# A change to a kernel

A Trainium2 kernel in Tile for eight cores. Each change is traced through the code before it is run; then its result is given, and at the end why.

## The inputs

From the reference program:

~~~python
D_MODEL = 2048
BATCH = 1
SEQ = 256
DEPTH = 2
GRID_W = 64
CTX_LEN = 256
GLA_HEADS = 4
GLA_DK = 256
GLA_DV = 256
GLA_KEY_W = GLA_HEADS * GLA_DK
GLA_VAL_W = GLA_HEADS * GLA_DV
GLA_GATE_RANK = 16
GLA_TAU = 16.0
GLA_CHUNK = 64
CONV_W = D_MODEL // 2
CONV_K = 3
POOL_W = D_MODEL
POOL_WINDOWS = (2, 4, 8, 16)
POOL_GROUP = POOL_W // len(POOL_WINDOWS)
E_SIZES = (GLA_KEY_W, GLA_VAL_W, GLA_GATE_RANK, GLA_GATE_RANK, GLA_KEY_W, GLA_VAL_W,
           CONV_W, CONV_W, CONV_W, CONV_W)
E_IN = sum(E_SIZES)
E_STATE_COLS = GLA_KEY_W + GLA_VAL_W + 2 * GLA_GATE_RANK
E_MIX = GLA_VAL_W + CONV_W
O_IN = 2 * POOL_W
LN_EPS = 1e-5
kernel_name = 'hybrid_gla_shortconv_pool_deepnorm_prefix'
_drawn_inputs = setup_float32
def setup_float32(seed: int = 0) -> dict:
    key = jax.random.key(0)
    ks = jax.random.split(key, 20)
    ne = (DEPTH + 1) // 2
    no = DEPTH // 2
    beta = (8.0 * DEPTH) ** -0.25
    def nrm(k, shape, s):
        return jax.random.normal(k, shape, jnp.float32) * s
    return {
        'x': nrm(ks[0], (BATCH, SEQ, D_MODEL), 1.0),
        'c': nrm(ks[1], (BATCH, D_MODEL), 1.0),
        'ctx': nrm(ks[2], (BATCH, CTX_LEN, D_MODEL), 1.0),
        'c_ctx': nrm(ks[3], (D_MODEL,), 1.0),
        'w_ada': nrm(ks[4], (DEPTH, D_MODEL, 3 * D_MODEL), 0.5 * D_MODEL ** -0.5),
        'b_ada': nrm(ks[5], (DEPTH, 3 * D_MODEL), 0.02),
        'ln_g': 1.0 + nrm(ks[6], (DEPTH, D_MODEL), 0.02),
        'ln_b': nrm(ks[7], (DEPTH, D_MODEL), 0.02),
        'w_in_e': nrm(ks[8], (ne, D_MODEL, E_IN), D_MODEL ** -0.5),
        'w_gate_f': nrm(ks[9], (ne, GLA_GATE_RANK, GLA_KEY_W), GLA_GATE_RANK ** -0.5),
        'b_gate_f': nrm(ks[10], (ne, GLA_KEY_W), 0.1),
        'w_gate_b': nrm(ks[11], (ne, GLA_GATE_RANK, GLA_KEY_W), GLA_GATE_RANK ** -0.5),
        'b_gate_b': nrm(ks[12], (ne, GLA_KEY_W), 0.1),
        'gla_norm_w': 1.0 + nrm(ks[13], (ne, GLA_DV), 0.02),
        'conv_w': nrm(ks[14], (ne, CONV_K, CONV_W), CONV_K ** -0.5),
        'w_out_e': nrm(ks[15], (ne, E_MIX, D_MODEL), beta * E_MIX ** -0.5),
        'w_in_o': nrm(ks[16], (no, D_MODEL, O_IN), D_MODEL ** -0.5),
        'w_pool': nrm(ks[17], (no, len(POOL_WINDOWS), POOL_GROUP, POOL_GROUP), POOL_GROUP ** -0.5),
        'pool_scale': 1.0 + nrm(ks[18], (no, POOL_W), 0.02),
        'w_out_o': nrm(ks[19], (no, POOL_W, D_MODEL), beta * POOL_W ** -0.5),
    }
def setup_float32(seed=0):
    import zlib
    import numpy as np
    out = dict(_drawn_inputs(seed))
    spreads = {}
    factors = {'ctx': 6.51,
     'c_ctx': 8.0,
     'b_ada': 6.833,
     'w_gate_f': 8.0,
     'b_gate_f': 8.0,
     'w_gate_b': 8.0,
     'b_gate_b': 8.0,
     'gla_norm_w': 48.163,
     'pool_scale': 49.293}
    for name, (base, spread) in spreads.items():
        noise = np.random.default_rng([zlib.crc32(name.encode()), seed]).standard_normal(out[name].shape)
        drawn = base * np.exp(spread * noise) if base else spread * noise
        out[name] = jnp.asarray(drawn.astype(out[name].dtype))
    for name, factor in factors.items():
        out[name] = (out[name] * factor).astype(out[name].dtype)
    return out
def setup_inputs():
    return {k: jnp.asarray(v).astype(jnp.bfloat16) for k, v in setup_float32(0).items()}
~~~

## The kernel

This version passes the check below. Parts that the changes do not touch are left out, as marked.

~~~python
import numpy as np
import ml_dtypes
from concourse import mybir
import concourse.bass as bass
from concourse.libnrt import PhysicalAddress, get_dma_mask_from_physical, logical_to_physical_core_id
BF = mybir.dt.bfloat16
F32 = mybir.dt.float32
ACT = mybir.ActivationFunctionType
ALU = mybir.AluOpType
AX = mybir.AxisListType
D = 2048
L = 256
KT = 16
EPS = 1e-5
ALPHA = 4.0 ** 0.25
SMALL = (1, 2, 4, 8, 16)
BIG = (32, 64, 128)
WINDOWS = (2, 4, 8, 16)
def input_shard_spec():
    every = ("core_a", "core_b", "hbm")
    return {
        "x": (None, None, every),
# ... lines 23 to 47 left out
def pool_table():
    tab = np.zeros((4, 128, 12), np.float32)
    for n, w in enumerate(WINDOWS):
        for r in range(4):
            lo = min(max(r - w // 2, 0), 4)
            hi = min(max(r + w - w // 2, 0), 4)
            for a in range(2):
                for half in range(2):
                    q = 2 * a + half
                    tab[n, 64 * half:64 * half + 64, 4 * a + r] = float(lo <= q < hi) - (hi - lo) * float(q == r)
            tab[n, :, 8 + r] = 1.0 / (hi - lo)
    return tab
def phys_of(arm, rank):
    base = arm.logical - arm.logical % 8
    return logical_to_physical_core_id(base + rank, arm.node_id_4)
def send_args(arm, rank):
    phys = phys_of(arm, rank)
    pa = PhysicalAddress.from_phys(phys, node_id=arm.node_id_4)
    return dict(pid=pa.pnc, routing_id=pa.rid, dma_engine_mask=get_dma_mask_from_physical(arm.pa.phys, phys))
def arrivals(arm, rank):
    return bin(get_dma_mask_from_physical(phys_of(arm, rank), arm.pa.phys)).count("1")
def kernel(tc, ins, outs):
    nc = tc.nc
# ... lines 71 to 75 left out
    PE, DVE, POOL, SP, SC = (mybir.EngineType.PE, mybir.EngineType.DVE, mybir.EngineType.Pool, mybir.EngineType.SP,
                             mybir.EngineType.Activation)
    sp = nc.sync.partition_id()
    with tc.sbuf_pool(name="sbuf", bufs=1) as pool, tc.psum_pool(name="psum", bufs=1) as ps, tc.manual_schedule():
        def sb(shape, dt, name, **kw):
            return pool.tile(shape, dt, name=name, **kw)
        def bank(name, i):
            return ps.tile([128, 512], F32, name=name, tag=f"bank{i}")
        def bankb(name, i):
            return ps.tile([128, 1024], BF, name=name, tag=f"bank{i}")
        mm = nc.tensor.matmul
        def warm(n):
            if n:
                w = bank("warm", 7)
                for _ in range(n):
                    mm(w[:], lhsT=wrm[:, 0:128], rhs=wrm[:], start=True, stop=True)
# ... lines 92 to 96 left out
        AB = sb([128, 2, 4, 256], BF, "AB")
        QG = sb([128, 2, 256], BF, "QG")
        CD = sb([128, 2, 2, 256], BF, "CD")
# ... lines 100 to 108 left out
        gat = [sb([128, 8, 256], BF, f"gat{t}") for t in range(2)]
        wie = ins["w_in_e"][0]
        wA = sb([128, KT, 288], BF, "wA", tag="wA")
        shared = [t[:] for t in (*uTx, uTc, AB, QG, CD, ya_all, yb_all, o_recv, mod1, *t_all, st1_all, z_recv, *z_all, st2_all, *gat)]
        UX, UX1, UC, SAX, SAC, SB, SCD, SYA, SO, SYB, SM1, ST0, ST1, SST1, SZ, SZ0, SZ1, SSA, SSB, SGA, SGB = range(21)
        with tc.collective(replica_groups=group, shared_outs=shared, sems=21) as cc:
            S = cc.sems
            incs = {}
            def bcast(i, dst, src, pat):
                incs[i] = (cc.remote_dma_broadcast_einops(dst, src, remote_sem=S[i], repeat=pat), dst)
            def arrive(i):
                cc.wait_inc(S[i], incs[i][0], acquire=[incs[i][1]])
            def swap(sends, waits):
                for arm in tc.SwitchCoreId([POOL], n=128):
                    r = arm.logical % 8
                    for i, dst, src in sends:
                        cc.remote_dma(dst(r % 2), src(r % 2), remote_sem=S[i], **send_args(arm, r ^ 1))
                    for i, dst, *n in waits:
                        cc.wait_inc(S[i], arrivals(arm, r ^ 1) * (n[0] if n else 1), acquire=[dst(r % 2)])
            DEP = mybir.DependencyInfo(mybir.DependencyClass.Sync, mybir.DependencyReason.DATA)
            big = []
            def ld(out, in_, after=None, eng=None):
                i = (eng or nc.sync).dma_start(out=out, in_=in_)
                if after is not None:
                    for a in (after if isinstance(after, (list, tuple)) else [after]):
                        tc.add_manual_dep(i.ins, a.ins.name, DEP, reason="pace")
                return i
            def ldw(out, in_, after=None):
                deps = [big[-2]] if len(big) >= 2 else []
                if after is not None:
                    deps += after if isinstance(after, list) else [after]
                big.append(ld(out, in_, after=deps))
            rows_c = sb([32, 128], BF, "rows_c")
            rows_b = sb([12, 128], BF, "rows_b")
            rows_v = sb([64, 128], BF, "rows_v")
            ident = sb([128, 128], BF, "ident")
            xo = sb([128, 2, 256], BF, "xo")
            co = sb([128, 2, 256], BF, "co")
            wada0 = sb([128, 2, KT, 256], BF, "wada0", tag="w16a")
            wB = sb([128, KT, 256], BF, "wB", tag="w8b")
            def halves(dst, src, after=None):
                v = src.rearrange("(k p) n -> p k n", p=128)
                for hh in range(2):
                    ldw(dst[:, 8 * hh:8 * hh + 8, :], v[:, 8 * hh:8 * hh + 8, :], after=after)
                    after = None
            pre = sb([128, 1], F32, "pre")
            mhalf = sb([128, 4], F32, "mhalf")
            nc.vector.memset(mhalf[:], -0.5)
            for i, (nm, n) in enumerate((("ln_g", 16), ("ln_b", 16))):
                ld(rows_v[16 * i:16 * i + 16, :], ins[nm][0].rearrange("(k p) -> k p", p=128), eng=nc.gpsimd)
            ld(rows_v[32:33, :], ins["b_gate_f"][0:1, :], eng=nc.gpsimd)
            ld(rows_v[33:34, :], ins["b_gate_b"][0:1, :], eng=nc.gpsimd)
            ld(rows_v[34:35, :], ins["gla_norm_w"][0:1, :], eng=nc.gpsimd)
            ld(rows_v[35:38, :], ins["conv_w"][0, :, :], eng=nc.gpsimd)
            ld(rows_v[38:40, :], ins["pool_scale"][0, :].rearrange("(k p) -> k p", p=128), eng=nc.gpsimd)
            wg_bf = sb([64, 2, 128], BF, "wg_bf")
            nc.gpsimd.memset(wg_bf[:], 0.0)
            for q in range(2):
                ld(wg_bf[32 * q:32 * q + 16, 0, :], ins["w_gate_f"][0, :, :], eng=nc.gpsimd)
                ld(wg_bf[32 * q + 16:32 * q + 32, 1, :], ins["w_gate_b"][0, :, :], eng=nc.gpsimd)
            wv0 = [ins["w_ada"][0, :, bass.ds(a * D + sp * 256, 256)].rearrange("(k p) n -> p k n", p=128) for a in range(2)]
            def ld_ada(a, hh):
                big.append(ld(wada0[:, a, 8 * hh:8 * hh + 8, :], wv0[a][:, 8 * hh:8 * hh + 8, :]))
            ld(wA[:, :, 256:288], wie[:, 2048:2080].rearrange("(k p) n -> p k n", p=128), eng=nc.scalar)
            ld(xo[:], ins["x"][0].rearrange("(a p) d -> p a d", p=128), eng=nc.scalar)
            ld_ada(0, 0)
            ld(rows_c[0:16, :], ins["c"][0].rearrange("(k p) -> k p", p=128), eng=nc.scalar)
            ld(rows_c[16:32, :], ins["c_ctx"][:].rearrange("(k p) -> k p", p=128), eng=nc.scalar)
            ld(ident[:], ident_d[:], eng=nc.scalar)
            nc.scalar.activation(pre[:], mhalf[:, 0:1], ACT.Silu)
            ld_ada(0, 1)
            acp_id = nc.scalar.partition_id()
            acp = acp_id % 2
            for l in range(2):
                ld(rows_b[6 * l:6 * l + 6, :], ins["b_ada"][l].rearrange("(a n) -> a n", a=3)[:, bass.ds(acp_id * 256, 256)].rearrange("a (k p) -> a k p", p=128), eng=nc.scalar)
            ld_ada(1, 0)
            ld_ada(1, 1)
            lnr = sb([4, 256], BF, "lnr")
            for i, nm in enumerate(("ln_g", "ln_b")):
                ld(lnr[2 * i:2 * i + 2, :], ins[nm][:, bass.ds(acp_id * 256, 256)], eng=nc.scalar)
            tab = sb([128, 12], F32, "tab")
            ld(tab[:], tab_d[bass.ds(acp_id // 2, 1), :, :].rearrange("o p c -> p (o c)"), eng=nc.scalar)
            par = sp % 2
            hd = sp // 2
            wAv = wie[:, bass.ds(par * 1024 + hd * 256, 256)].rearrange("(k p) n -> p k n", p=128)
            big.append(ld(wA[:, 0:8, 0:256], wAv[:, 0:8, :]))
            big.append(ld(wA[:, 8:12, 0:256], wAv[:, 8:12, :]))
            wrm = sb([128, 512], BF, "wrm")
            nc.vector.memset(wrm[:], 0.0)
            ones_bf = sb([128, 128], BF, "ones_bf")
            nc.vector.memset(ones_bf[:], 1.0)
            ones_f = sb([128, 256], F32, "ones_f")
            nc.vector.memset(ones_f[:], 1.0)
            for g in gat:
                nc.vector.memset(g[:], 0.0)
# ... lines 204 to 210 left out
            def own_T(v, raw):
                for j in range(2):
                    for a_ in range(2):
                        nc.tensor.transpose(xTv[v][:, j, 128 * a_:128 * a_ + 128], raw[:, a_, 128 * j:128 * j + 128], ident[:])
# ... lines 215 to 220 left out
            ax = sb([128, 2, 256], F32, "ax")
            for a, hh in ((0, 0), (0, 1), (1, 0), (1, 1)):
                for j in range(2):
                    for k in range(8 * hh, 8 * hh + 8):
                        mm(mp[:, 4 * a + 2 * j:4 * a + 2 * j + 2], lhsT=wada0[:, a, k, 128 * j:128 * j + 128], rhs=sil[:, k, :], start=a == 0 and j == 0 and k == 0, stop=k == KT - 1, skip_group_check=True)
                if (a, hh) == (0, 0):
                    nc.tensor.transpose(tp[:, 32:44], rows_b[:, :], ident[0:12, 0:12])
                    nc.vector.tensor_copy(out=cb[:], in_=tp[:, 32:44])
                    ts_(out=cb[:, 2:4], in0=cb[:, 2:4], scalar1=1.0, scalar2=None, op0=ALU.add)
                    ts_(out=cb[:, 8:10], in0=cb[:, 8:10], scalar1=1.0, scalar2=None, op0=ALU.add)
            nc.tensor.transpose(tp[:, 64:104], rows_v[0:40, :], ident[0:40, 0:40])
            lnp = [bank("lnp", 6), bank("lnp", 5)]
            for i, q in enumerate((0, 2, 1, 3)):
                mm(lnp[i // 2][:, 256 * (i % 2):256 * (i % 2) + 256], lhsT=ident[0:4, q:q + 1].to_broadcast([4, 128]), rhs=lnr[:], start=True, stop=True)
            warm(5)
            ms = sb([128, 4, 2], F32, "ms")
            mev = tt_(out=ms[:], in0=mp[:, 0:8].rearrange("p (t v) -> p t v", v=2), in1=cb[:, 0:4].unsqueeze(2).to_broadcast([128, 4, 2]), op=ALU.add)
            uo = [sb([128, 2, 256], BF, f"uo{v}") for v in range(2)]
            for j in range(2):
                xev = ts_(out=uo[0][:, j, :], in0=xTv[0][:, j, :], scalar1=ms[:, 2 + j, 0:1], scalar2=ms[:, j, 0:1], op0=ALU.mult, op1=ALU.add)
                bcast((UX, UX1)[j], uTx[j][:], uo[0][:, j, :], "R p f -> S p R f")
            nc.scalar.activation(pre[:], mhalf[:, 0:1], ACT.Softplus)
# ... lines 243 to 253 left out
            fold = sb([128, 64], F32, "fold")
            tt_(out=fold[:], in0=ident[:, 0:64], in1=ident[:, 64:128], op=ALU.add)
            mgt = sb([128, 2, 256], BF, "mgt")
            tt_(out=mgt[:].rearrange("p a (r c) -> p (a r) c", c=64), in0=fold[:].unsqueeze(1).to_broadcast([128, 8, 64]),
# ... lines 258 to 260 left out
            arrive(UX1)
            wBv = wie[:, bass.ds(2080 + par * 1024 + hd * 256, 256)].rearrange("(k p) n -> p k n", p=128)
            big.append(ld(wA[:, 12:16, 0:256], wAv[:, 12:16, :], after=xev))
            ld(co[:], ins["ctx"][0].rearrange("(a p) d -> p a d", p=128), after=xev)
            for hh in range(2):
                big.append(ld(wB[:, 8 * hh:8 * hh + 8, :], wBv[:, 8 * hh:8 * hh + 8, :], after=xev))
            wCD = sb([128, 2, KT, 256], BF, "wCD", tag="w16a")
            nla = [sb([128, 2, 256], F32, f"nla{v}") for v in range(2)]
            rT = [sb([64, 256], BF, f"rT{v}") for v in range(2)]
            gx = sb([128, 514], F32, "gx")
# ... lines 271 to 275 left out
            pend = []
            def fill(n):
                for _ in range(min(n, len(pend))):
                    f = pend.pop(0)
                    f()
            def ux(v, k):
                return uTx[k % 2][:, k // 2, :] if v == 0 else uTc[:, k // 2, k % 2, :]
            KORD = (list(range(0, 12, 2)), list(range(1, 12, 2)), list(range(12, KT)))
            def proj_a(v):
                aps = [bank("ap", 4), bank("ap", 5)]
                for ks in KORD:
                    for t in range(2):
                        for k in ks:
                            pend.append(lambda t=t, k=k: mm(aps[t][:, 0:288], lhsT=ux(v, k)[:, 128 * t:128 * t + 128], rhs=wA[:, k, :], start=k == 0, stop=k == KT - 1, skip_group_check=True))
                return aps
            def evac_r(v, aps):
                for t in range(2):
                    nc.vector.tensor_copy(out=rtk[v][:, t, 0:32], in_=aps[t][:, 256:288])
                    tt_(out=rtk[v][:, t, 32:64], in0=aps[t][:, 256:288], in1=rtk[v][:, t, 0:32], op=ALU.subtract)
            def evac_ab(v, aps):
                for t in range(2):
                    i = nc.scalar.copy(AB[:, bass.ds(acp, 1), 2 * v + t, :], aps[t][:, 0:256].unsqueeze(1))
                return i
            def gate_r(v):
                rp = bankb("rp", 1)
                for t in range(2):
                    nc.tensor.transpose(rp[0:64, 128 * t:128 * t + 128], rtk[v][:, t, :], ident[:])
                nc.scalar.copy(rT[v][:], rp[0:64, 0:256])
            def gate_zmm(v):
                zp = bank("zp", (2, 1)[v])
                for d in range(2):
                    mm(zp[:, 256 * d:256 * d + 256], lhsT=wg_bf[:, d, :], rhs=rT[v][:], start=True, stop=True)
                return zp
            def gate_act_z(v, zp):
                for d in range(2):
                    i = nc.scalar.activation(nla[v][:, d, :], zp[:, 256 * d:256 * d + 256], ACT.Softplus, scale=-1.0, bias=nbg[:, d:d + 1])
                return i
            def gate_scan(v):
                t = (gx, gc)[v]
                for d in range(2):
                    nc.vector.tensor_tensor_scan(out=t[:, 257 * d + 1:257 * d + 257], data0=ones_f[:], data1=nla[v][:, d, :], initial=0.0, op0=ALU.mult, op1=ALU.add)
            gop = gx[:, 1:513]
            gref = gx[:].rearrange("p (d w) -> p d w", w=257)
            dfs = {}
            def level_diff(s, eng=None):
                sub = (eng or nc.vector).tensor_tensor
                nb = 128 // s
                df = sb([128, 2, 256], F32, f"df{s}", tag="df", bufs=8)
                opv = gop.rearrange("p (d b h s) -> p d b h s", d=2, b=nb, h=2)
                dfv = df[:].rearrange("p d (b h s) -> p d b h s", b=nb, h=2)
                ref = gref[:, :, s:257:2 * s].unsqueeze(3).to_broadcast([128, 2, nb, s])
                sub(out=dfv[:, :, :, 0, :], in0=ref, in1=opv[:, :, :, 0, :], op=ALU.subtract)
                sub(out=dfv[:, :, :, 1, :], in0=opv[:, :, :, 1, :], in1=ref, op=ALU.subtract)
                dfs[s] = df
            des = {}
            kdec = sb([128, 2, 256], BF, "kdec")
            qdec = sb([128, 2, 256], BF, "qdec")
            tots = sb([128, 2], F32, "tots")
            def level_exp(s):
                des[s] = sb([128, 2, 256], BF, f"de{s}", tag="de", bufs=8)
                nc.scalar.activation(des[s][:], dfs[s][:], ACT.Exp, scale=-1.0 / 16)
            def projT(w, name, i):
                o = bank(name, i)
                for hh in range(2):
                    for m in range(2):
                        for k in range(8 * hh, 8 * hh + 8):
                            pend.append(lambda m=m, k=k: mm(o[:, 256 * m:256 * m + 256], lhsT=w[:, k, 128 * m:128 * m + 128], rhs=ux(0, k), start=k == 0 and m == 0, stop=k == KT - 1, skip_group_check=True))
                return o
            kqk = sb([128, 3, 256], BF, "kqk")
            kcx = sb([128, 256], BF, "kcx")
            W = {}
            def level_mul(s, eng=None):
                mul = (eng or nc.vector).tensor_tensor
                nb = 128 // s
                w = sb([128, 2, 256], BF, f"wl{s}", tag="wl", bufs=8)
                wvw = w[:].rearrange("p d (b h s) -> p d b h s", b=nb, h=2)
                dev = des[s][:].rearrange("p d (b h s) -> p d b h s", b=nb, h=2)
                kv = kqk[:].rearrange("p d (b h s) -> p d b h s", b=nb, h=2)
                for h in range(2):
                    mul(out=wvw[:, :, :, h, :], in0=dev[:, :, :, h, :], in1=kv[:, h:h + 2, :, h, :], op=ALU.mult)
                W[s] = w
            cmb = sb([128, 11, 64], BF, "cmb")
            lev_ps = {}
            def score_mm(s):
                w = W[s]
                if s == 128:
                    mm(ab[:, 0, 128:256], lhsT=w[:, 0, 0:128], rhs=w[:, 0, 128:256], start=True, stop=True)
                    mm(ab[:, 1, 0:128], lhsT=w[:, 1, 128:256], rhs=w[:, 1, 0:128], start=True, stop=True)
                elif s == 64:
                    for t in range(2):
                        o = 128 * t
                        mm(ab[0:64, t, o + 64:o + 128], lhsT=w[:, 0, o:o + 64], rhs=w[:, 0, o + 64:o + 128], start=True, stop=True)
                        mm(ab[64:128, t, o:o + 64], lhsT=w[:, 1, o + 64:o + 128], rhs=w[:, 1, o:o + 64], start=True, stop=True)
                elif s == 32:
                    for t in range(2):
                        for h in range(2):
                            o, p0 = 128 * t + 64 * h, 64 * h
                            mm(ab[p0:p0 + 64, t, o:o + 64], lhsT=w[:, 0, o:o + 64], rhs=w[:, 0, o:o + 64], start=True, stop=True)
                    for t in range(2):
                        for h in range(2):
                            o, p0 = 128 * t + 64 * h, 64 * h
                            mm(ab[p0 + 32:p0 + 64, t, o:o + 32], lhsT=w[:, 1, o + 32:o + 64], rhs=w[:, 1, o:o + 32], start=True, stop=True)
                else:
                    n = SMALL[::-1].index(s)
                    c = bank("cps", 2 + n % 2)[:, 0:192].rearrange("p (a c) -> p a c", a=3)
                    lev_ps[s] = c
                    for t in range(2):
                        for b in range(4):
                            o = 128 * t + 32 * b
                            for d in range(2):
                                mm(c[32 * b:32 * b + 32, d, 32 * t:32 * t + 32], lhsT=w[:, d, o:o + 32], rhs=w[:, d, o:o + 32], start=True, stop=True)
                            if s == 16:
                                mm(c[32 * b:32 * b + 32, 2, 32 * t:32 * t + 32], lhsT=kqk[:, 0, o:o + 32], rhs=kqk[:, 1, o:o + 32], start=True, stop=True)
            def score_mask(s):
                n = SMALL[::-1].index(s)
                lo, hi = (0, 3) if n == 0 else (2 * n + 1, 2 * n + 3)
                tt_(out=cmb[:, lo:hi, :].rearrange("p a (t c) -> p a t c", t=2), in0=lev_ps[s][:, 0:hi - lo, :].rearrange("p a (t c) -> p a t c", t=2), in1=masks[:, lo:hi, :].unsqueeze(2).to_broadcast([128, hi - lo, 2, 32]), op=ALU.mult)
            def score_sum(s):
                n = SMALL[::-1].index(s)
                lo, hi = (0, 3) if n == 0 else (2 * n + 1, 2 * n + 3)
                for i in range(lo, hi):
                    mm(red[:, 0:64], lhsT=ident[:], rhs=cmb[:, i, :], start=i == 0, stop=i == 10, skip_group_check=True)
            a0 = proj_a(0)
            fill(24)
            own_T(1, co)
            for j in range(2):
                if j == 0:
                    nc.scalar.activation(uo[1][:, j, :], xTv[1][:, j, :], ACT.Identity, scale=ms[:, 2 + j, 1:2], bias=ms[:, j, 1:2])
                else:
                    ts_(out=uo[1][:, j, :], in0=xTv[1][:, j, :], scalar1=ms[:, 2 + j, 1:2], scalar2=ms[:, j, 1:2], op0=ALU.mult, op1=ALU.add)
            bcast(UC, uTc[:], uo[1][:], "R p j f -> S p R j f")
            fill(32)
            evac_r(0, a0)
            bp = projT(wB, "bp", 6)
            fill(6)
            gate_r(0)
            abev = evac_ab(0, a0)
            swap([(SAX, lambda p: AB[:, p, 0:2, :], lambda p: AB[:, p, 0:2, :])], [])
            arrive(UC)
            wCv = wie[:, bass.ds(5152 - par * 1024 + hd * 256, 256)].rearrange("(k p) n -> p k n", p=128)
            fill(3)
            z0 = gate_zmm(0)
            zev = gate_act_z(0, z0)
            ldw(wCD[:, 0, 0:8, :], wCv[:, 0:8, :], after=[abev, zev])
            gate_scan(0)
            nc.scalar.activation(pre[:], mhalf[:, 0:1], ACT.Exp)
            level_diff(128, nc.gpsimd)
            level_diff(32)
            fill(64)
            bsend = sb([128, 256], BF, "bsend")
            nc.vector.tensor_copy(out=bsend[:], in_=bp[:, bass.ds((1 - dvp) * 256, 256)])
            level_diff(16)
            bev = nc.scalar.copy(QG[:, bass.ds(acp, 1), :], bp[:, bass.ds(acp * 256, 256)].unsqueeze(1))
            ldw(wCD[:, 0, 8:16, :], wCv[:, 8:16, :], after=bev)
            masks = sb([128, 11, 32], BF, "masks")
            ld(masks[:], mask_d[:])
            halves(wCD[:, 1], wie[:, bass.ds(6176 + par * 1024 + hd * 256, 256)])
            swap([(SB, lambda p: QG[:, p, :], lambda p: bsend[:])], [(SAX, lambda p: AB[:, 1 - p, 0:2, :])])
            woe = sb([128, KT, 256], BF, "woe")
            halves(woe, ins["w_out_e"][0])
            wpl = sb([128, 4, 256], BF, "wpl")
            for h in range(2):
                half = par if h == 0 else (1 - par)
                ld(wpl[:, 2 * h:2 * h + 2, :],
                   ins["w_pool"][0, bass.ds(hd, 1), bass.ds(half * 256, 256), bass.ds(par * 256, 256)].rearrange("o (k p) n -> p (o k) n", p=128))
            wgt0 = sb([128, KT, 256], BF, "wgt0", tag="w8")
            halves(wgt0, ins["w_ada"][0, :, bass.ds(2 * D + sp * 256, 256)])
            level_exp(32)
            level_exp(16)
            a1 = proj_a(1)
            fill(2)
            kp = bankb("kp", 3)
            for t in range(2):
                nc.tensor.transpose(kp[:, 128 * t:128 * t + 128], AB[:, 0, t, bass.ds(pep * 128, 128)], ident[:])
            fill(15)
            nc.vector.tensor_copy(out=kqk[:, 0, :], in_=kp[:, 0:256])
            nc.vector.tensor_copy(out=kqk[:, 2, :], in_=kp[:, 0:256])
            level_diff(8)
            level_exp(8)
            swap([], [(SB, lambda p: QG[:, 1 - p, :])])
# ... lines 456 to 465 left out
            score_mm(32)
            fill(5)
            score_mm(16)
            level_mul(8)
            level_diff(2)
            level_exp(2)
            fill(5)
            level_diff(1)
            score_mm(8)
            fill(64)
            evac_r(1, a1)
            cp_bank = projT(wCD[:, 0], "cp", 6)
            fill(3)
            level_exp(1)
            level_exp(128)
# ... lines 481 to 484 left out
            score_mask(16)
            fill(3)
            z1 = gate_zmm(1)
            dp_bank = projT(wCD[:, 1], "dp", 4)
            score_sum(16)
            gate_act_z(1, z1)
            nc.scalar.activation(pre[:], mhalf[:, 0:1], ACT.Exp)
            level_mul(128, nc.gpsimd)
            swap([(SAC, lambda p: AB[:, p, 2:4, :], lambda p: AB[:, p, 2:4, :])], [])
            wada1s = sb([128, 2, KT, 256], BF, "wada1s")
            level_mul(4)
            score_mask(8)
            score_mm(4)
            fill(3)
            score_sum(8)
            level_mul(2)
            score_mask(4)
            score_mm(2)
            fill(3)
            score_sum(4)
            level_mul(1)
            score_mask(2)
            score_mm(1)
            fill(3)
            score_sum(2)
            level_mul(64, nc.gpsimd)
            swap([], [(SAC, lambda p: AB[:, 1 - p, 2:4, :])])
            wav = [ins["w_ada"][1, :, bass.ds(a * D + sp * 256, 256)].rearrange("(k p) n -> p k n", p=128) for a in range(2)]
            for a, hh in ((1, 0),):
                ldw(wada1s[:, a, 8 * hh:8 * hh + 8, :], wav[a][:, 8 * hh:8 * hh + 8, :])
            score_mask(1)
            score_mm(128)
            fill(3)
            score_sum(1)
            score_mm(64)
            gate_scan(1)
            ts_(out=tots[:, 0:1], in0=gc[:, 256:257], scalar1=-1.0 / 16, scalar2=None, op0=ALU.mult)
            nc.scalar.activation(kdec[:, 1, :], gc[:, 257:513], ACT.Exp, scale=-1.0 / 16)
            nc.scalar.activation(kdec[:, 0, :], gc[:, 1:257], ACT.Exp, scale=1.0 / 16, bias=tots[:, 0:1])
            fill(8)
            kc = bankb("kc", 5)
            for t in range(2):
                nc.tensor.transpose(kc[:, 128 * t:128 * t + 128], AB[:, 0, 2 + t, bass.ds(pep * 128, 128)], ident[:])
            fill(4)
            st = [sb([128, 256], BF, f"st{i}") for i in range(2)]
            def abq(off):
                f = abf[:]
                return f[:, 0:512].rearrange("p (t w) -> p t w", t=4)[:, off:4 - off:3 - 2 * off, :]
            nc.scalar.copy(st[0][:].rearrange("p (t i) -> p t i", t=2), abq(0))
            nc.scalar.copy(st[1][:].rearrange("p (t i) -> p t i", t=2), abq(1))
            nc.scalar.activation(qdec[:, 0, :], gx[:, 1:257], ACT.Exp, scale=-1.0 / 16)
            nc.scalar.activation(qdec[:, 1, :], gx[:, 257:513], ACT.Exp, scale=1.0 / 16, bias=tots[:, 1:2])
            nc.gpsimd.tensor_tensor(out=qdec[:], in0=qdec[:], in1=kqk[:, 1:2, :].to_broadcast([128, 2, 256]), op=ALU.mult)
            tt_(out=kdec[:], in0=kdec[:], in1=kc[:, 0:256].unsqueeze(1).to_broadcast([128, 2, 256]), op=ALU.mult)
            ktp = bankb("ktp", 1)
            for d in range(2):
                for a in range(2):
                    nc.tensor.transpose(ktp[:, 128 * (2 * d + a):128 * (2 * d + a) + 128], kdec[:, d, 128 * a:128 * a + 128], ident[:])
            kdT = sb([128, 4, 128], BF, "kdT")
            nc.vector.tensor_copy(out=kdT[:], in_=ktp[:, 0:512].rearrange("p (t c) -> p t c", t=4))
            std = st[0][:].rearrange("p (t w) -> p t w", t=2)
            for b in range(4):
                nc.vector.tensor_copy(out=std[32 * b:32 * b + 32, :, 32 * b:32 * b + 32], in_=red[32 * b:32 * b + 32, 0:64].rearrange("p (t c) -> p t c", t=2))
            fill(4)
            s0p = bank("s0p", 5)
            s0 = sb([128, 2, 256], BF, "s0")
            for d in range(2):
                for a in range(2):
                    mm(s0p[:, 256 * d:256 * d + 256], lhsT=kdT[:, 2 * d + a, :], rhs=AB[:, 1, 2 + a, :], start=a == 0, stop=a == 1)
            nc.scalar.copy(s0[:], s0p[:].rearrange("p (d n) -> p d n", d=2))
            op = [bank("op", 1), bank("op", 3)]
            for t in range(2):
                mm(op[t][:, 0:256], lhsT=st[1][:, 128 * (1 - t):128 * (1 - t) + 128], rhs=AB[:, 1, 1 - t, :], start=True, stop=False)
                mm(op[t][:, 0:256], lhsT=st[0][:, 128 * t:128 * t + 128], rhs=AB[:, 1, t, :], start=False, stop=False)
            fill(2)
            for t in range(2):
                for d in range(2):
                    mm(op[t][:, 0:256], lhsT=qdec[:, d, 128 * t:128 * t + 128], rhs=s0[:, d, :], start=False, stop=d == 1)
            os_ = [sb([128, 256], BF, f"os{t}", tag="ws", bufs=4) for t in range(2)]
            nc.scalar.copy(os_[0][:], op[0][:, 0:256])
            oev = nc.vector.tensor_copy(out=os_[1][:], in_=op[1][:, 0:256])
            swap([(SO, lambda p, t=t: o_recv[:, 256 * t:256 * t + 256], lambda p, t=t: os_[t][:]) for t in range(2)], [(SO, lambda p: o_recv[:], 2)])
            wio = [sb([128, KT, 256], BF, "wio0", tag="w8b"), sb([128, KT, 288], BF, "wio1", tag="wA")]
            wiov = [ins["w_in_o"][0, :, bass.ds(a * D + sp * 256, 256)].rearrange("(k p) n -> p k n", p=128) for a in range(2)]
            def ld_wio(a, hh, after=None):
                ldw(wio[a][:, 8 * hh:8 * hh + 8, 0:256], wiov[a][:, 8 * hh:8 * hh + 8, :], after=after)
            ldw(wada1s[:, 1, 8:16, :], wav[1][:, 8:16, :], after=oev)
            ldw(wada1s[:, 0, 0:8, :], wav[0][:, 0:8, :])
            fill(64)
            cds = sb([128, 2, 256], BF, "cds", tag="wl", bufs=8)
            def evac_cd(i, b_):
                if i == 0:
                    nc.scalar.copy(cds[:, i, :], b_[:, bass.ds((1 - acp) * 256, 256)])
                else:
                    nc.vector.tensor_copy(out=cds[:, i, :], in_=b_[:, bass.ds((1 - dvp) * 256, 256)])
                return nc.scalar.copy(CD[:, bass.ds(acp, 1), i, :], b_[:, bass.ds(acp * 256, 256)].unsqueeze(1))
            evac_cd(0, cp_bank)
            gbs = sb([128, 256], F32, "gbs", tag="de", bufs=8)
            nc.scalar.activation(gbs[:], QG[:, 1, :], ACT.Silu)
            gw = sb([128, 256], F32, "gw", tag="de", bufs=8)
            nc.scalar.mul(gw[:], gbs[:], cols[:, 34:35])
            ssq = sb([128, 2], F32, "ssq")
            o_sum = [sb([128, 256], F32, f"o_sum{t}", tag="de", bufs=8) for t in range(2)]
            o_sq = sb([128, 256], F32, "o_sq", tag="de", bufs=8)
            for t in range(2):
                tt_(out=o_sum[t][:], in0=op[t][:, 0:256], in1=o_recv[:, 256 * t:256 * t + 256], op=ALU.add)
                nc.scalar.activation(o_sq[:], o_sum[t][:], ACT.Square, accum_out=ssq[:, t:t + 1])
            cdev = evac_cd(1, dp_bank)
            ldw(wada1s[:, 0, 8:16, :], wav[0][:, 8:16, :], after=cdev)
            sv = sb([128, 2], F32, "sv")
            ts_(out=sv[:], in0=ssq[:], scalar1=1.0 / 256, scalar2=EPS, op0=ALU.mult, op1=ALU.add)
            rr = sb([128, 2], F32, "rr")
            nc.gpsimd.tensor_tensor(out=rr[:], in0=sv[:], in1=mhalf[:, 0:2], op=ALU.pow)
            swap([(SCD, lambda p: CD[:, p], lambda p: cds[:])], [])
            on = sb([128, 2, 128], BF, "on")
            otp = bankb("otp", 2)
            gp = bank("gp", 5)
            def gate0(j):
                for k in range(KT):
                    mm(gp[:, j:j + 1], lhsT=wgt0[:, k, 128 * j:128 * j + 128], rhs=sil[:, k, 0:1], start=j == 0 and k == 0, stop=k == KT - 1, skip_group_check=True)
            def mod_mm(a, j):
                for k in range(KT):
                    mm(gp[:, 2 + 2 * a + j:3 + 2 * a + j], lhsT=wada1s[:, a, k, 128 * j:128 * j + 128], rhs=sil[:, k, 0:1], start=False, stop=k == KT - 1, skip_group_check=True)
            warm(3)
            gate0(0)
            gate0(1)
            for t in range(2):
                ts_(out=on[:, t, :], in0=o_sum[t][:, bass.ds(dvp * 128, 128)], scalar1=rr[:, t:t + 1], scalar2=None, op0=ALU.mult)
                nc.tensor.transpose(otp[:, 128 * t:128 * t + 128], on[:, t, :], ident[:])
            swap([], [(SCD, lambda p: CD[:, 1 - p])])
            uc = sb([128, 4, 64], F32, "uc", tag="de", bufs=8)
            cv = sb([128, 4, 64], F32, "cv", tag="de", bufs=8)
            nc.gpsimd.tensor_tensor(out=uc[:].rearrange("p r c -> p (r c)"), in0=CD[:, 0, 0, :], in1=CD[:, 0, 1, :], op=ALU.mult)
            stt(out=cv[:].rearrange("p r c -> p (r c)"), in0=CD[:, 0, 0, :], scalar=cols[:, 36:37], in1=CD[:, 0, 1, :], op0=ALU.mult, op1=ALU.mult)
            yb = sb([128, 256], BF, "yb")
            yev = tt_(out=yb[:], in0=otp[:, 0:256], in1=gw[:], op=ALU.mult)
            bcast(SYB, yb_all[:], yb[:], "R p f -> S p R f")
            mod_mm(1, 0)
            mod_mm(1, 1)
            mod_mm(0, 0)
            mod_mm(0, 1)
            warm(6)
            gas = sb([128, 256], F32, "gas", tag="de", bufs=8)
            nc.scalar.activation(gas[:], CD[:, 1, 1, :], ACT.Silu)
            gab = sb([128, 256], F32, "gab", tag="de", bufs=8)
            nc.gpsimd.tensor_tensor(out=gab[:], in0=gas[:], in1=CD[:, 1, 0, :], op=ALU.mult)
            stt(out=cv[:, :, 1:64], in0=uc[:, :, 0:63], scalar=cols[:, 35:36], in1=cv[:, :, 1:64], op0=ALU.mult, op1=ALU.add)
            stt(out=cv[:, :, 0:63], in0=uc[:, :, 1:64], scalar=cols[:, 37:38], in1=cv[:, :, 0:63], op0=ALU.mult, op1=ALU.add)
            ya = sb([128, 256], BF, "ya")
            yaev = tt_(out=ya[:], in0=gab[:], in1=cv[:].rearrange("p r c -> p (r c)"), op=ALU.mult)
            bcast(SYA, ya_all[:], ya[:], "R p f -> S p R f")
            gt0 = sb([128, 2], F32, "gt0")
            tt_(out=gt0[:], in0=gp[:, 0:2], in1=cb[:, 4:6], op=ALU.add)
            m1s = sb([128, 4], F32, "m1s")
            tt_(out=m1s[:], in0=gp[:, 2:6], in1=cb[:, 6:10], op=ALU.add)
            bcast(SM1, mod1[:], m1s[:], "R p a -> S p R a")
            ld_wio(0, 0, yaev)
            ld_wio(0, 1)
            arrive(SYB)
            o0 = [bank("o0", 0), bank("o0", 4)]
            for j in range(2):
                for r in range(8):
                    mm(o0[j][:, 0:256], lhsT=woe[:, r, 128 * j:128 * j + 128], rhs=yb_all[:, r, :], start=r == 0, stop=False)
            arrive(SYA)
            gmo = sb([128, 2], F32, "gmo")
            tt_(out=gmo[:], in0=m1s[:, 2:4], in1=cols[:, bass.ds(dv * 2, 2)], op=ALU.mult)
            gg = sb([128, 2], F32, "gg")
            tt_(out=gg[:], in0=gt0[:], in1=gmo[:], op=ALU.mult)
            axg = sb([128, 2, 256], F32, "axg", tag="df", bufs=8)
            for j in range(2):
                nc.scalar.mul(axg[:, j, :], ax[:, j, :], gmo[:, j:j + 1])
            tm = [sb([128, 256], BF, f"tm{j}") for j in range(2)]
            tf = [sb([128, 256], F32, f"tf{j}", tag="df", bufs=8) for j in range(2)]
            tsq = [sb([128, 256], BF, f"tsq{j}") for j in range(2)]
            tb = [sb([128, 256], BF, f"tb{j}") for j in range(2)]
            for j in range(2):
                for r in range(8):
                    mm(o0[j][:, 0:256], lhsT=woe[:, 8 + r, 128 * j:128 * j + 128], rhs=ya_all[:, r, :], start=False, stop=r == 7)
                tmev = stt(out=tm[j][:], in0=o0[j][:, 0:256], scalar=gg[:, j:j + 1], in1=axg[:, j, :], op0=ALU.mult, op1=ALU.add)
                bcast(ST0 + j, t_all[j][:], tm[j][:], "R p f -> S p R f")
            arrive(SM1)
# ... lines 666 to 669 left out
            tt_(out=gm[:, :, :, 1], in0=mod1[:, :, 2:4], in1=lnbc, op=ALU.mult)
            tt_(out=gm[:, :, :, 1], in0=gm[:, :, :, 1], in1=mod1[:, :, 0:2], op=ALU.add)
            gmb = sb([128, KT, 2], BF, "gmb")
            nc.vector.tensor_copy(out=gmb[:], in_=gm[:].rearrange("p r j c -> p (r j) c"))
            for j in range(2):
                stt(out=tf[j][:], in0=o0[j][:, 0:256], scalar=gt0[:, j:j + 1], in1=ax[:, j, :], op0=ALU.mult, op1=ALU.add)
                nc.scalar.activation(tsq[j][:], tf[j][:], ACT.Square)
                if j == 0:
                    nc.scalar.copy(tb[j][:], tf[j][:])
                else:
                    nc.vector.tensor_copy(out=tb[j][:], in_=tf[j][:])
            cst = [sb([128, 2, 2], BF, f"cst{a}") for a in range(2)]
            csc = [sb([2, 256], BF, f"csc{a}") for a in range(2)]
            def colsum(a):
                csp = bank("csp", (2, 7)[a])
                for m in range(2):
                    for k in range(KT):
                        mm(csp[:, 2 * m:2 * m + 2], lhsT=wio[a][:, k, 128 * m:128 * m + 128], rhs=gmb[:, k, :], start=k == 0, stop=k == KT - 1)
                nc.vector.tensor_copy(out=cst[a][:], in_=csp[:, 0:4].rearrange("p (m c) -> p m c", c=2))
            def colsum_t(a):
                ctp = bankb("ctp", (5, 1)[a])
                for m in range(2):
                    nc.tensor.transpose(ctp[0:2, 128 * m:128 * m + 128], cst[a][:, m, :], ident[:])
                nc.vector.tensor_copy(out=csc[a][:], in_=ctp[0:2, 0:256])
# ... lines 694 to 711 left out
            wada1g = sb([128, 2, KT, 256], BF, "wada1g", tag="w16a")[:, 0]
            halves(wada1g, ins["w_ada"][1, :, bass.ds(2 * D + sp * 256, 256)])
            arrive(ST0)
            arrive(ST1)
            arrive(SST1)
            xp = [bank("xp", 1), bank("xp", 3)]
            def xp_mm(j, t):
                for r in range(8):
                    mm(xp[t][:, 0:256], lhsT=t_all[j][:, r, 128 * t:128 * t + 128], rhs=wio[0][:, 2 * r + j, :], start=j == 0 and r == 0, stop=False, skip_group_check=True)
            xp_mm(0, 0)
            xp_mm(0, 1)
            def moments(src, name, k):
                tot = sb([128, 4], F32, name + "tot")
                nc.vector.tensor_reduce(out=tot[:], in_=src[:].rearrange("p r f -> p f r"), axis=AX.X, op=ALU.add)
                m2 = sb([128, 2], F32, name + "m2")
                stt(out=m2[:], in0=tot[:, 0:2], scalar=-k / (float(D) * D), in1=tot[:, 0:2], op0=ALU.mult, op1=ALU.mult)
                nmu = sb([128, 2], F32, name + "nmu")
                ts_(out=nmu[:], in0=tot[:, 0:2], scalar1=-1.0 / D, scalar2=None, op0=ALU.mult)
                ve = sb([128, 2], F32, name + "ve")
                stt(out=ve[:], in0=tot[:, 2:4], scalar=k / D, in1=m2[:], op0=ALU.mult, op1=ALU.add)
                ts_(out=ve[:], in0=ve[:], scalar1=0.0, scalar2=EPS * k, op0=ALU.max, op1=ALU.add)
                rstd = sb([128, 2], F32, name + "rstd")
# ... lines 734 to 744 left out
            def gfill(n):
                for _ in range(min(n, len(gpend))):
                    m, j, r = gpend.pop(0)
                    mm(gtp[m][:, 0:256], lhsT=wio[1][:, 2 * r + j, 128 * m:128 * m + 128], rhs=t_all[j][:, r, :], start=j == 0 and r == 0, stop=False, skip_group_check=True)
                    if j == 1 and r == 7:
                        mm(gtp[m][:, 0:256], lhsT=csc[1][:, 128 * m:128 * m + 128], rhs=nmT[:], start=False, stop=True, skip_group_check=True)
# ... lines 751 to 789 left out
            def gate_act(j):
                gpre = sb([128, 256], F32, f"gpre{j}", tag="df", bufs=8)
                tt_(out=gpre[:], in0=gtp[j][:, 0:256], in1=rb1[:], op=ALU.mult)
                nc.scalar.activation(gpre[:], gpre[:], ACT.Silu)
                stt(out=gs[j][:].rearrange("p (r c) -> p r c", r=4), in0=gpre[:].rearrange("p (r c) -> p r c", r=4), scalar=cols[:, 38 + j:39 + j], in1=invb, op0=ALU.mult, op1=ALU.mult)
            def pool_out(j):
                tt_(out=zz[j][:], in0=pp[j][:, 0:256], in1=gs[j][:], op=ALU.mult)
                bcast(SZ0 + j, z_all[j][:], zz[j][:], "R p f -> S p R f")
# ... lines 798 to 812 left out
            def residual(t):
                stt(out=a1[t][:], in0=a1r[:, 256 * t:256 * t + 256], scalar=nmu1[:, t:t + 1], in1=lna[:, 0, :], op0=ALU.add, op1=ALU.mult)
                stt(out=a1[t][:], in0=a1[t][:], scalar=rs1[:, t:t + 1], in1=lna[:, 1, :], op0=ALU.mult, op1=ALU.add)
# ... lines 816 to 866 left out
~~~

## The check

Each version is built for the chip and then run in the instruction-level simulator with its race detector on. The run must end, and the outputs must be finite and agree with the reference within bounds. A version can fail by a data race, a semaphore race, a deadlock, NaN or inf, wrong values, a read of memory that it has not written, or a refusal by the build. The simulator fills memory that was never written with NaN and refuses most reads of bytes that still belong to an earlier tile. Tile gives a tile its slot at its first write; tiles of one tag take their slots in the order in which the code first writes them, while other ready work may be reordered; a deadlock over slots is found when the kernel is built.

## Change 1, to the kernel above

~~~diff
--- before.py
+++ after.py
@@ -133,8 +133,9 @@
                     for a in (after if isinstance(after, (list, tuple)) else [after]):
                         tc.add_manual_dep(i.ins, a.ins.name, DEP, reason="pace")
                 return i
+            lag = [2]
             def ldw(out, in_, after=None):
-                deps = [big[-2]] if len(big) >= 2 else []
+                deps = [big[-lag[0]]] if len(big) >= lag[0] else []
                 if after is not None:
                     deps += after if isinstance(after, list) else [after]
                 big.append(ld(out, in_, after=deps))
@@ -312,8 +313,10 @@
                 return i
             def gate_scan(v):
                 t = (gx, gc)[v]
+                i = []
                 for d in range(2):
-                    nc.vector.tensor_tensor_scan(out=t[:, 257 * d + 1:257 * d + 257], data0=ones_f[:], data1=nla[v][:, d, :], initial=0.0, op0=ALU.mult, op1=ALU.add)
+                    i.append(nc.vector.tensor_tensor_scan(out=t[:, 257 * d + 1:257 * d + 257], data0=ones_f[:], data1=nla[v][:, d, :], initial=0.0, op0=ALU.mult, op1=ALU.add))
+                return i[0]
             gop = gx[:, 1:513]
             gref = gx[:].rearrange("p (d w) -> p d w", w=257)
             dfs = {}
@@ -412,12 +415,12 @@
             abev = evac_ab(0, a0)
             swap([(SAX, lambda p: AB[:, p, 0:2, :], lambda p: AB[:, p, 0:2, :])], [])
             arrive(UC)
+            scev = gate_scan(0)
             wCv = wie[:, bass.ds(5152 - par * 1024 + hd * 256, 256)].rearrange("(k p) n -> p k n", p=128)
             fill(3)
             z0 = gate_zmm(0)
-            zev = gate_act_z(0, z0)
-            ldw(wCD[:, 0, 0:8, :], wCv[:, 0:8, :], after=[abev, zev])
-            gate_scan(0)
+            gate_act_z(0, z0)
+            ldw(wCD[:, 0, 0:8, :], wCv[:, 0:8, :], after=[abev, scev])
             nc.scalar.activation(pre[:], mhalf[:, 0:1], ACT.Exp)
             level_diff(128, nc.gpsimd)
             level_diff(32)
@@ -429,15 +432,11 @@
             ldw(wCD[:, 0, 8:16, :], wCv[:, 8:16, :], after=bev)
             masks = sb([128, 11, 32], BF, "masks")
             ld(masks[:], mask_d[:])
+            lag[0] = 3
             halves(wCD[:, 1], wie[:, bass.ds(6176 + par * 1024 + hd * 256, 256)])
             swap([(SB, lambda p: QG[:, p, :], lambda p: bsend[:])], [(SAX, lambda p: AB[:, 1 - p, 0:2, :])])
             woe = sb([128, KT, 256], BF, "woe")
             halves(woe, ins["w_out_e"][0])
-            wpl = sb([128, 4, 256], BF, "wpl")
-            for h in range(2):
-                half = par if h == 0 else (1 - par)
-                ld(wpl[:, 2 * h:2 * h + 2, :],
-                   ins["w_pool"][0, bass.ds(hd, 1), bass.ds(half * 256, 256), bass.ds(par * 256, 256)].rearrange("o (k p) n -> p (o k) n", p=128))
             wgt0 = sb([128, KT, 256], BF, "wgt0", tag="w8")
             halves(wgt0, ins["w_ada"][0, :, bass.ds(2 * D + sp * 256, 256)])
             level_exp(32)
@@ -510,7 +509,7 @@
             level_mul(64, nc.gpsimd)
             swap([], [(SAC, lambda p: AB[:, 1 - p, 2:4, :])])
             wav = [ins["w_ada"][1, :, bass.ds(a * D + sp * 256, 256)].rearrange("(k p) n -> p k n", p=128) for a in range(2)]
-            for a, hh in ((1, 0),):
+            for a, hh in ((1, 0), (1, 1)):
                 ldw(wada1s[:, a, 8 * hh:8 * hh + 8, :], wav[a][:, 8 * hh:8 * hh + 8, :])
             score_mask(1)
             score_mm(128)
@@ -525,7 +524,7 @@
             kc = bankb("kc", 5)
             for t in range(2):
                 nc.tensor.transpose(kc[:, 128 * t:128 * t + 128], AB[:, 0, 2 + t, bass.ds(pep * 128, 128)], ident[:])
-            fill(4)
+            fill(6)
             st = [sb([128, 256], BF, f"st{i}") for i in range(2)]
             def abq(off):
                 f = abf[:]
@@ -545,7 +544,7 @@
             std = st[0][:].rearrange("p (t w) -> p t w", t=2)
             for b in range(4):
                 nc.vector.tensor_copy(out=std[32 * b:32 * b + 32, :, 32 * b:32 * b + 32], in_=red[32 * b:32 * b + 32, 0:64].rearrange("p (t c) -> p t c", t=2))
-            fill(4)
+            fill(6)
             s0p = bank("s0p", 5)
             s0 = sb([128, 2, 256], BF, "s0")
             for d in range(2):
@@ -568,8 +567,8 @@
             wiov = [ins["w_in_o"][0, :, bass.ds(a * D + sp * 256, 256)].rearrange("(k p) n -> p k n", p=128) for a in range(2)]
             def ld_wio(a, hh, after=None):
                 ldw(wio[a][:, 8 * hh:8 * hh + 8, 0:256], wiov[a][:, 8 * hh:8 * hh + 8, :], after=after)
-            ldw(wada1s[:, 1, 8:16, :], wav[1][:, 8:16, :], after=oev)
-            ldw(wada1s[:, 0, 0:8, :], wav[0][:, 0:8, :])
+            ldw(wada1s[:, 0, 0:8, :], wav[0][:, 0:8, :], after=oev)
+            ldw(wada1s[:, 0, 8:16, :], wav[0][:, 8:16, :])
             fill(64)
             cds = sb([128, 2, 256], BF, "cds", tag="wl", bufs=8)
             def evac_cd(i, b_):
@@ -590,7 +589,6 @@
                 tt_(out=o_sum[t][:], in0=op[t][:, 0:256], in1=o_recv[:, 256 * t:256 * t + 256], op=ALU.add)
                 nc.scalar.activation(o_sq[:], o_sum[t][:], ACT.Square, accum_out=ssq[:, t:t + 1])
             cdev = evac_cd(1, dp_bank)
-            ldw(wada1s[:, 0, 8:16, :], wav[0][:, 8:16, :], after=cdev)
             sv = sb([128, 2], F32, "sv")
             ts_(out=sv[:], in0=ssq[:], scalar1=1.0 / 256, scalar2=EPS, op0=ALU.mult, op1=ALU.add)
             rr = sb([128, 2], F32, "rr")
@@ -623,7 +621,7 @@
             mod_mm(1, 1)
             mod_mm(0, 0)
             mod_mm(0, 1)
-            warm(6)
+            warm(5)
             gas = sb([128, 256], F32, "gas", tag="de", bufs=8)
             nc.scalar.activation(gas[:], CD[:, 1, 1, :], ACT.Silu)
             gab = sb([128, 256], F32, "gab", tag="de", bufs=8)
@@ -640,6 +638,12 @@
             bcast(SM1, mod1[:], m1s[:], "R p a -> S p R a")
             ld_wio(0, 0, yaev)
             ld_wio(0, 1)
+            lag[0] = 2
+            wpl = sb([128, 4, 256], BF, "wpl")
+            for h in range(2):
+                half = par if h == 0 else (1 - par)
+                ld(wpl[:, 2 * h:2 * h + 2, :],
+                   ins["w_pool"][0, bass.ds(hd, 1), bass.ds(half * 256, 256), bass.ds(par * 256, 256)].rearrange("o (k p) n -> p (o k) n", p=128))
             arrive(SYB)
             o0 = [bank("o0", 0), bank("o0", 4)]
             for j in range(2):
~~~

### Trace

1. Hunks in the diff's order.
   - `ldw`: the depth becomes `lag = [2]`, read as `big[-lag[0]]`. This affects manual DMA dependencies only.
   - `gate_scan`: collects its two scan instructions and returns `i[0]`. It reads `ones_f` and `nla[v]`, and writes `gx` or `gc`.
   - After `arrive(UC)`: `scev = gate_scan(0)` now stands before `gate_zmm(0)` and `gate_act_z(0, z0)`. The `wCD` load depends on `scev` instead of `zev`, and the old call is removed.
   - `lag[0] = 3` is set before the `wCD[:, 1]` halves, and the `wpl` tile and its two loads leave this place.
   - `wada1s` (1, 1) is loaded with (1, 0).
   - Two `fill(4)` calls become `fill(6)`.
   - The `wada1s` (0, 0) load takes `oev`, (0, 1) follows it, and the load after `cdev` goes.
   - `warm(6)` becomes `warm(5)` on bank 7.
   - After `ld_wio(0, 1)`: `lag[0] = 2`, then `wpl` and its loads.

2. Can `big[-lag[0]]` index out of range or point forward? `lag` is 2 or 3, and the guard is `len(big) >= lag[0]`. When the first `ldw` runs, `big` holds four `ld_ada` loads, two `wA` loads, the third `wA` load and two `wB` loads, nine in all. Index -3 names an earlier DMA on the same sync queue. A dependency on an earlier load of the same queue, which `tc.manual_schedule()` already keeps in order, cannot form a cycle here; the guard line closes this.

3. `gate_scan` returns `i[0]`, the scan for d = 0. `ld` takes `a.ins.name` of each item, as it did of `zev`. `after=[abev, scev]` is a list, so `deps += after` works. The operand has the same form as before.

4. Does the moved scan still read written bytes? `gate_scan(0)` runs `data1=nla[v][:, d, :]` with v = 0. Trip d = 0 reads `nla[0][:, 0, :]`, 256 fp32 values per partition, into `gx[:, 1:257]`. Trip d = 1 reads `nla[0][:, 1, :]` into `gx[:, 258:514]`. The tile comes from `nla = [sb([128, 2, 256], F32, f"nla{v}") for v in range(2)]`, which allocates and writes nothing.

5. Who writes `nla[0]`? The printed writer is in `gate_act_z`: `nc.scalar.activation(nla[v][:, d, :], zp[:, 256 * d:256 * d + 256], ACT.Softplus, ...)`. It is called with v = 0 once, in `gate_act_z(0, z0)`, which now follows `scev = gate_scan(0)`. Its input `zp` is produced by `gate_zmm(0)`, also after the scan. Before the change the order was `gate_zmm(0)`, `gate_act_z(0, z0)`, `gate_scan(0)`.

6. Could scheduling put the activation ahead of the scan anyway? Dependencies are taken from the traced order, so the scan is a read with no earlier writer, and the later activation becomes a write-after-read behind it. The semaphore therefore orders the Softplus after the scan. The pool is also under `tc.manual_schedule()`. No printed line gives an edge in the other direction.

7. Could an unprinted line fill `nla[0]` first? Lines 271 to 275 are left out after `gx` is made; `gc`, `rtk` and the like have to be made somewhere, but nothing printed calls for a memset of `nla`, whose full extent the Softplus covers. The printed code offers no earlier write. Even were such a fill there, the scan would integrate a constant in place of the gates and `gx` would be wrong.

8. Does that reach the outputs? `level_diff` reads `gop = gx[:, 1:513]`, `level_exp` turns the differences into decays, and `level_mul` multiplies them into the scores. `qdec` also reads `gx`. No later `gate_scan(0)` repairs `gx`; `gate_scan(1)` writes `gc`, after `gate_act_z(1, z1)`. So the bad read is consumed, but it occurs first, at the scan itself.

9. Does the move make a deadlock? The scan waits on no later instruction, the activation waits for the scan, and the `wCD` load waits for `abev` and the scan. The `wCD` tag "w16a" also waits for release of `wada0`, whose readers are the earlier `mp` matmuls. All edges point backwards, so no cycle arises from these lines.

10. `wada1s` halves: (1, 0), (1, 1), (0, 0) and (0, 1) each load once, before the first `mod_mm(1, 0)` in program order. Every half of `wada1s` has one writer, and the reads of all 16 k follow. The removed `after=cdev` was a "pace" dependency, and `wada1s` has its own name with no sharing tag shown.

11. The fills: after `a1` drains with `fill(64)`, `cp` queues 32. The printed `fill(3)` leaves 29, and the one after `score_mask(16)` 26, before `dp` adds 32 for 58. Four `fill(3)` calls leave 46 and `fill(8)` leaves 38, so 6 of `cp` remain. The first `fill(6)` ends `cp` exactly at 32. The second leaves 26, `fill(2)` 24, and `fill(64)` empties the list before `evac_cd(0, cp_bank)`. Any fill among the left-out lines only lowers these counts. The filled groups use banks 6 and 4, while `kc` and `s0p` use 5, `ktp` 1, and `op` 1 and 3.

12. `warm(5)` only drops one throwaway matmul into bank 7. `wpl` keeps its name, shape and two writes covering `[0:4]`; its reader is in left-out lines, and the pool matmuls writing `pp` belong after the `xp` stage, below the new place. `half` and `par` are still defined there. The order closes it as far as printed.

13. Weighing: the load pacing, the fills and the `wpl` move look harmless. The reordered scan is certain on every schedule: `nla[0]` has no writer before its read, so the vector engine reads a tile that has never been written and, by Tile's rule, has not yet been given a slot. NaN further on would be a consequence of that read, and a build stop would have the same cause. The forecast is a failure by a read of unwritten memory.

Verdict before the run: it reads memory that it has not written, or goes out of bounds (chance of passing: 3 in 100).

### Result

The version read memory that it had not written, or went out of bounds.

~~~text
concourse.bass_interp.WorkerFailure: Worker process crashed during simulation: 1 (exit code 1), 2 (exit code 1), 3 (exit code 1), 4 (exit code 1), 5 (exit code 1), 6 (exit code 1), 7 (exit code 1), 8 (exit code 1)
Worker 1 raised RuntimeError: Attempt to read data for sbuf tensor nla0_311 (id: 57) accessed memory that's uninitialized
(The other workers' errors are in this exception's `raised`, and on stderr.)
~~~

## Trying a fix

Steps 4 to 6 found this fault: `nla0_311` (id 57), reported by worker 1, is `nla[0]`, which `scev = gate_scan(0)` reads before `gate_act_z(0, z0)` writes it. The scan must follow that activation and still precede the `ldw` that takes `scev`.

~~~diff
--- before.py
+++ after.py
@@ -416,9 +416,9 @@
             swap([(SAX, lambda p: AB[:, p, 0:2, :], lambda p: AB[:, p, 0:2, :])], [])
             arrive(UC)
-            scev = gate_scan(0)
             wCv = wie[:, bass.ds(5152 - par * 1024 + hd * 256, 256)].rearrange("(k p) n -> p k n", p=128)
             fill(3)
             z0 = gate_zmm(0)
             gate_act_z(0, z0)
+            scev = gate_scan(0)
             ldw(wCD[:, 0, 0:8, :], wCv[:, 0:8, :], after=[abev, scev])
             nc.scalar.activation(pre[:], mhalf[:, 0:1], ACT.Exp)
~~~

Both halves of `nla[0]` are now written by the Softplus before either scan reads them, and `gate_scan(1)` already follows `gate_act_z(1, z1)`. The `wCD` load still waits for the first scan, an earlier instruction, so no cycle forms. The first fault may have hidden one in the lag of 3, the longer fills or the later `wpl` load, whose reader is not printed; the counts in step 11 and the tile dependencies make that unlikely. Chance of passing: 93 in 100.

The patched version passed the check.

The run confirms that the moved call was the fault; the patched version was not run on a chip. The patch cures it by restoring the scan's producer and adds no order beyond that. It gives up the early place of `scev = gate_scan(0)`, while the `wCD` load still waits for the scan. The lag, fill, `wada1s`, `warm` and `wpl` hunks passed together and are not proven one by one.

## Why change 1 failed

Tile takes dependencies from the traced order, so a read traced before its producer has nothing to wait for, and the later write is only ordered behind it. Before the change, `gate_act_z(0, z0)` stood ahead of `gate_scan(0)` and gave the scan its producer. A chip would be harmed as well (not run): the scan would integrate leftover SBUF bytes instead of gates, and `level_diff` and `qdec` use the result.

The trace in hindsight. The forecast was right. Steps 5 and 6 decided it, and both hold: one names the sole printed writer, the other shows that no dependency turns the order round.

Recounted over the printed lines: nine loads in `big` before the first `ldw` (four, two, one, two); in step 11 the queue goes 32, 29, 26, 58, 46, 38, 32, 26, 24, then empty.

Step 7 rested on left-out lines, and the result settles its doubt: the bytes were uninitialized, so nothing unprinted filled them. Step 12 placed the reader of `wpl` in left-out lines. The patched version keeps the lag, fill, `wada1s`, `warm` and `wpl` edits, so together they do not fail this check.

To carry over. When a call is moved earlier, for whatever reason, list each tile that the call reads and find what writes those bytes; if their only writer now comes later in the code, the read has no producer to wait for.
